# A change to a kernel

A Trainium2 kernel in Tile. Each change is traced through the code before it is run; then its result is given, and at the end why.

## The reference

~~~python
import jax, jax.numpy as jnp
from jax import lax
import numpy as np
D_MODEL = 1024
BATCH = 1
SEQ = 512
DEPTH = 1
CHUNK = 64
CONV_WIDTH = D_MODEL // 2
CONV_GROUPS = 8
CONV_K = 3
ATTN_HEADS = 8
HEAD_DIM = 64
ATTN_WIDTH = ATTN_HEADS * HEAD_DIM
N_BRANCH = 2
Q_BLOCK = 128
FFN_HIDDEN = 2816
FFN_CONV_K = 3
EPS = 1e-6
IN_SPLITS = (CONV_WIDTH, CONV_WIDTH, CONV_WIDTH, ATTN_WIDTH, ATTN_WIDTH, ATTN_WIDTH, ATTN_HEADS, N_BRANCH * D_MODEL)
IN_WIDTH = sum(IN_SPLITS)
kernel_name = "hybrid_gated_conv_fox_convffn"
def rms_norm(x, g):
    x32 = x.astype(jnp.float32)
    y = x32 * lax.rsqrt(jnp.mean(x32 * x32, axis=-1, keepdims=True) + EPS)
    return y.astype(x.dtype) * g
def causal_dwconv(x, w):
    K = w.shape[0]
    S = x.shape[1]
    xp = jnp.pad(x, ((0, 0), (K - 1, 0), (0, 0)))
    y = xp[:, K - 1:K - 1 + S, :] * w[K - 1]
    for k in range(K - 1):
        y = y + xp[:, k:k + S, :] * w[k]
    return y
def forgetting_attention(q, k, v, log_f):
    B, S, H, hd = q.shape
    scale = 1.0 / np.sqrt(hd).astype(np.float32)
    F = jnp.cumsum(log_f, axis=1).transpose(0, 2, 1)
    qh = q.transpose(0, 2, 1, 3).astype(jnp.float32) * scale
    kh = k.transpose(0, 2, 1, 3).astype(jnp.float32)
    vh = v.transpose(0, 2, 1, 3).astype(jnp.float32)
    nb = S // Q_BLOCK
    q_blocks = qh.reshape(B, H, nb, Q_BLOCK, hd).transpose(2, 0, 1, 3, 4)
    fq_blocks = F.reshape(B, H, nb, Q_BLOCK).transpose(2, 0, 1, 3)
    k_pos = jnp.arange(S)
    def one_block(args):
        q_blk, fq_blk, i = args
        q_pos = i * Q_BLOCK + jnp.arange(Q_BLOCK)
        s = jnp.einsum('bhqd,bhkd->bhqk', q_blk, kh) + fq_blk[..., None] - F[:, :, None, :]
        s = jnp.where(k_pos[None, :] <= q_pos[:, None], s, -jnp.inf)
        p = jax.nn.softmax(s, axis=-1)
        return jnp.einsum('bhqk,bhkd->bhqd', p, vh)
    o = lax.map(one_block, (q_blocks, fq_blocks, jnp.arange(nb)))
    o = o.transpose(1, 0, 3, 2, 4).reshape(B, S, H * hd)
    return o.astype(q.dtype)
def setup_inputs(seed: int = 0) -> dict:
    key = jax.random.key(seed)
    ks = jax.random.split(key, 16)
    f32 = jnp.float32
    L = DEPTH
    x = jax.random.normal(ks[0], (BATCH, SEQ, D_MODEL), f32)
    norm_mix_g = 1.0 + 0.02 * jax.random.normal(ks[1], (L, D_MODEL), f32)
    w_in = jax.random.normal(ks[2], (L, D_MODEL, IN_WIDTH), f32) * D_MODEL ** -0.5
    b_f = 2.0 + 0.5 * jax.random.normal(ks[3], (L, ATTN_HEADS), f32)
    b_gate = 0.02 * jax.random.normal(ks[4], (L, N_BRANCH * D_MODEL), f32)
    conv_mix_w = jax.random.normal(ks[5], (L, CONV_K, CONV_WIDTH), f32) * CONV_K ** -0.5
    w_out_conv = jax.random.normal(ks[6], (L, CONV_WIDTH, D_MODEL), f32) * CONV_WIDTH ** -0.5
    w_out_attn = jax.random.normal(ks[7], (L, ATTN_WIDTH, D_MODEL), f32) * ATTN_WIDTH ** -0.5
    w_o = jax.random.normal(ks[8], (L, D_MODEL, D_MODEL), f32) * D_MODEL ** -0.5
    norm_ffn_g = 1.0 + 0.02 * jax.random.normal(ks[9], (L, D_MODEL), f32)
    w_up = jax.random.normal(ks[10], (L, D_MODEL, 2 * FFN_HIDDEN), f32) * D_MODEL ** -0.5
    conv_ffn_w = jax.random.normal(ks[11], (L, FFN_CONV_K, 2 * FFN_HIDDEN), f32) * FFN_CONV_K ** -0.5
    w_down = jax.random.normal(ks[12], (L, FFN_HIDDEN, D_MODEL), f32) * FFN_HIDDEN ** -0.5
    norm_f_g = 1.0 + 0.02 * jax.random.normal(ks[13], (D_MODEL,), f32)
    return {"x": x, "norm_mix_g": norm_mix_g, "w_in": w_in, "b_f": b_f, "b_gate": b_gate,
            "conv_mix_w": conv_mix_w, "w_out_conv": w_out_conv, "w_out_attn": w_out_attn,
            "w_o": w_o, "norm_ffn_g": norm_ffn_g, "w_up": w_up, "conv_ffn_w": conv_ffn_w,
            "w_down": w_down, "norm_f_g": norm_f_g}
def reference(x, norm_mix_g, w_in, b_f, b_gate, conv_mix_w, w_out_conv, w_out_attn,
              w_o, norm_ffn_g, w_up, conv_ffn_w, w_down, norm_f_g):
    B, S, _ = x.shape
    split_idx = list(np.cumsum(IN_SPLITS)[:-1])
    for l in range(DEPTH):
        h = rms_norm(x, norm_mix_g[l])
        proj = h @ w_in[l]
        cb, cc, cin, q, k, v, f_logit, g_logit = jnp.split(proj, split_idx, axis=-1)
        u = causal_dwconv(cc * cin, conv_mix_w[l])
        y_conv = (cb * u) @ w_out_conv[l]
        log_f = jax.nn.log_sigmoid((f_logit + b_f[l]).astype(jnp.float32))
        o = forgetting_attention(q.reshape(B, S, ATTN_HEADS, HEAD_DIM),
                                 k.reshape(B, S, ATTN_HEADS, HEAD_DIM),
                                 v.reshape(B, S, ATTN_HEADS, HEAD_DIM), log_f)
        y_attn = o @ w_out_attn[l]
        gates = jax.nn.sigmoid(g_logit + b_gate[l])
        g_conv, g_attn = jnp.split(gates, 2, axis=-1)
        x = x + (g_conv * y_conv + g_attn * y_attn) @ w_o[l]
        h = rms_norm(x, norm_ffn_g[l])
        up = causal_dwconv(h @ w_up[l], conv_ffn_w[l])
        a, b = jnp.split(up, 2, axis=-1)
        x = x + (jax.nn.silu(a) * b) @ w_down[l]
    return rms_norm(x, norm_f_g)
_drawn_inputs = setup_inputs
def setup_inputs(seed=0):
    import zlib
    import numpy as np
    out = dict(_drawn_inputs(seed))
    spreads = {}
    factors = {'norm_mix_g': 2.673, 'b_gate': 8.0, 'norm_ffn_g': 11.562, 'norm_f_g': 7.506}
    for name, (base, spread) in spreads.items():
        noise = np.random.default_rng([zlib.crc32(name.encode()), seed]).standard_normal(out[name].shape)
        drawn = base * np.exp(spread * noise) if base else spread * noise
        out[name] = __import__('jax').numpy.asarray(drawn.astype(out[name].dtype))
    for name, factor in factors.items():
        out[name] = (out[name] * factor).astype(out[name].dtype)
    return out
~~~

## The kernel

This version passes the check below. Parts that the changes do not touch are left out, as marked.

~~~python
from contextlib import ExitStack
import concourse.bass as bass
import concourse.tile as tile
from concourse import mybir
from concourse.masks import make_identity
from concourse._compat import with_exitstack
F32 = mybir.dt.float32
F32R = mybir.dt.float32r
AF = mybir.ActivationFunctionType
ALU = mybir.AluOpType
P = 128
D = 1024
S = 512
KB = D // P
NT = S // P
H = 8
HD = 64
CW = 512
FFN = 2816
NP = FFN // P
EPS = 1e-6
AHEAD = 4
LOOK = 7
NRAW = AHEAD + 1
NWARM = 7
NPP = 4
NCT = 5
BIG = 1e30
PADL, PADR = 16, 120
G1, G2, GF, BG, CM, CF, BF = 0, 8, 16, 24, 40, 52, 184
ME, MO = 185, 186
NV = 187
VW = 4 * HD + H
PADW = {"h": 32, "l": 16}
PHASES = ((0, 12), (12, NP))
NG = 42
NF = 7
STEPS = (
    tuple(((i, q), (i, q + 1)) for i, q in ((0, 0), (0, 2), (1, 0), (1, 2), (0, 4), (1, 4)))
    + tuple(((i, q), (i, q + 1)) for i in (3, 2) for q in (0, 2, 4)),
    (
        ((2, 6), (2, 7)), ((2, 8), (2, 9)), ((0, 6), (0, 7)), ((2, 10), (0, 8)), ((0, 9), (0, 10)),
        ((1, 6), (1, 7)), ((1, 8), (1, 9)), ((1, 10),),
    ),
)
HELD = 2
GS = 2
NFF = len(STEPS[0]) + len(STEPS[1])
UPS = (3, 7)
NUP = NFF + 2 * (8 - GS)
PLAIN = [(m, k) for m in (6, 7) for k in range(*PHASES[1])]
PCUTS = (0, 4, 12, 20)
@with_exitstack
def block_kernel(ctx, tc, xT, vecs, wv, win, wmix, wo, wup, wst, wdp, outT):
    nc = tc.nc
    PSUM = bass.MemoryType.PSUM
    cp = ctx.enter_context(tc.tile_pool(name="cp", bufs=1))
    wp = ctx.enter_context(tc.tile_pool(name="wp", bufs=2))
    ps = ctx.enter_context(tc.tile_pool(name="ps", bufs=1, space=PSUM))
    def keep(ins):
        return tc.keep_in_program_order(ins)
    def bank(i, name):
        return ps.tile([P, S], F32, tag=f"b{i}", name=name)
    def ring(*ids):
        st = [0]
        def f(name):
            st[0] += 1
            return bank(ids[(st[0] - 1) % len(ids)], name)
        return f
    vec = cp.tile([P, NV], F32, tag="vec", name="vec")
    def col(i):
        return vec[:, i : i + 1]
    ident = cp.tile([P, P], F32, tag="ident", name="ident")
    make_identity(nc, ident)
    ones = cp.tile([P, P], F32, tag="ones", name="ones")
    nc.vector.memset(ones, 1.0)
    tbl = cp.tile([4 * H, 1], F32, tag="tbl", name="tbl")
# ... lines 78 to 81 left out
    def wi(i):
        return (f"in{i}", win[i], D)
    conv_i = [[4 + i, 8 + i, i] for i in range(4)]
    qk_i = [[12 + i, 16 + i] for i in range(4)]
    early = qk_i[0] + qk_i[1]
    late = conv_i[0] + qk_i[2] + conv_i[1] + qk_i[3] + conv_i[2] + conv_i[3] + [20, 28]
    dsp = ctx.enter_context(tc.tile_pool(name="dsp", bufs=1, space=bass.MemoryType.DRAM))
    sums = {}
    groups = [[NFF + 2 * j, NFF + 2 * j + 1] for j in range(KB - GS)]
    ngate = len(groups)
    groups += [[NUP + 2 * j, NUP + 2 * j + 1] for j in range(len(UPS))]
    nup = len(groups)
    groups += [list(range(n, min(n + 2, NFF - 1))) for n in range(0, NFF - 1, 2)] + [[NFF - 1]]
    nstep = [len(d) for d in STEPS[0] + STEPS[1]] + [2] * (2 * (KB - GS) + 2 * len(UPS))
    todo = []
    def group(i):
        ns = groups[i]
        t = dsp.tile([P, len(ns), D], F32, tag=f"sum{i}", name=f"sum{i}")
        for k, n in enumerate(ns):
            sums[n] = t[:, k, :]
        w = wst[ns[0] : ns[-1] + 1].rearrange("n p c -> p n c")
        h = nstep[ns[0]]
        w, f = ((lambda a, b, z=z: z[:, :, a * h * P // 2 : b * h * P // 2]) for z in (w, t))
        def copy(dst, src):
            return lambda: keep(nc.sync.dma_start(dst, src))
        def add(dst, src):
            return lambda: keep(nc.gpsimd.dma_start(dst, src, accum_op=ALU.add))
        return [
            copy(f(0, 4), w(6, 10)),
            add(f(0, 4), w(0, 4)),
            copy(f(4, 6), f(0, 2)),
            add(f(4, 6), w(2, 4)),
            copy(f(6, 8), f(4, 6)),
            add(f(6, 8), w(4, 6)),
        ]
    for i0, i1 in ((0, ngate), (ngate, len(groups))):
        for i in range(i0, i1, 4):
            todo += [op for ops in zip(*(group(x) for x in range(i, min(i + 4, i1)))) for op in ops]
    def tick():
        if todo:
            todo.pop(0)()
    def double(n):
        h = nstep[n]
        return [(f"P{n}", wst[n, :, : 3 * h * P], 3 * h * P), (f"F{n}", sums[n][:, : 4 * h * P], 4 * h * P)]
    def up_n(j):
        return [NUP + 2 * UPS.index(j) + d for d in range(2)]
    def gate_n(j):
        return [NFF + 2 * (j - GS) + d for d in range(2)]
    stream = [(f"v{kb}", wv[kb], S + H) for kb in range(KB)]
    stream += [wi(i) for i in early + late]
    for j in range(KB):
        if 0 < j < GS:
            stream += [wi(20 + j), wi(28 + j)]
        elif j:
            for n in gate_n(j):
                stream += double(n)
        stream.append((f"mix{j}", wmix[j], D))
    stream += [(f"wo{j}", wo[j], D) for j in range(KB)]
    n = 0
    for ph, (j0, j1) in enumerate(PHASES):
        for j in range(j0, j1):
            if j in UPS:
                for m in up_n(j):
                    stream += double(m)
            else:
                stream += [(f"up{m}", wup[m], D) for m in (2 * j, 2 * j + 1)]
        for _ in STEPS[ph]:
            stream += double(n)
            n += 1
    for c, (a, b) in enumerate(zip(PCUTS, PCUTS[1:])):
        stream.append((f"dp{c}", wdp[:, a * P : b * P], (b - a) * P))
    gs0 = [nm for nm, *_ in stream].index("mix0")
    raws, parts, order = [], [], {}
    later = []
    held = [0]
    def after_split():
        st = ExitStack()
        for ins in order.values():
            st.enter_context(tc.issue_after(ins))
        return st
    def load(upto):
        for k in range(len(raws), min(upto, len(stream) - 1) + 1):
            nm, src, ncol = stream[k]
            if held[0] == NRAW:
                return
            held[0] += 1
            raw = wp.tile([P, D], F32, tag="raw", name=f"raw_{nm}", bufs=NRAW)
            if k == 0:
                keep(nc.scalar.dma_start(raw[:, :VW], src[:, :VW]))
                keep(nc.sync.dma_start(raw[:, VW:ncol], src[:, VW:]))
            else:
                keep(nc.sync.dma_start(raw[:, :ncol], src))
            raws.append(raw[:, :ncol])
    def run_later(k, us):
        n = 0
        while n < len(later):
            if later[n][0] <= k and later[n][1] <= us + 0.1:
                us -= later[n][1]
                with after_split():
                    later.pop(n)[3]()
            elif later[n][0] <= k:
                return
            else:
                n += 1
    def flush(banks=None):
        while any(banks is None or set(w[2]) & set(banks) for w in later):
            with after_split():
                later.pop(0)[3]()
    def split(hl=None):
        k = len(parts)
        if k == len(stream):
            return
        nm, _, ncol = stream[k]
        load(k + (LOOK if k >= gs0 else AHEAD))
        if k >= gs0 and (nm[0] in "imwu" or nm[0] == "F" and int(nm[1:]) % 2):
            tick()
            if nm[0] in "m":
                tick()
        if hl is None:
            hl = []
            for x in "hl":
                if k == 0:
                    wp.tile([P, PADW[x]], F32, tag=f"pad{x}", name=f"pad_{x}")
                hl.append(wp.tile([P, D], F32R, tag=f"w{x}", name=f"w{x}_{nm}", bufs=2)[:, :ncol])
        hi, lo = hl
        raw = raws[k]
        if k < 2:
            if k:
                keep(nc.scalar.activation(hi[:, :VW], raw[:, :VW], AF.Copy))
            else:
                keep(nc.vector.tensor_copy(hi[:, :VW], raw[:, :VW]))
            keep(nc.vector.tensor_copy(hi[:, VW:], raw[:, VW:]))
        else:
            ins = nc.scalar.activation(hi, raw, AF.Copy)
            order["hi"] = ins.ins
            if k < KB:
                keep(ins)
        ins = nc.vector.tensor_sub(lo, raw, hi.bitcast(F32))
        order["lo"] = ins.ins
        if k < KB:
            keep(ins)
        held[0] -= 1
        parts.append((hi, lo))
        run_later(k, 0.45 if nm[0] in "PF" and int(nm[1:]) >= NUP else {"u": 1.7, "P": 1.6, "F": 0.75, "d": 0}.get(nm[0], 3.5))
    def chunk(name, hl=None):
        k = chunk.n
        chunk.n += 1
        assert stream[k][0] == name
        if len(parts) == k:
            split(hl)
        return parts[k]
    chunk.n = 0
    halves = [slice(0, S // 2), slice(S // 2, S)]
    def mm3(out, wh, wl, xh, xl, start, stop):
        n = out.shape[-1]
        cut = [slice(a, a + 2 * P) for a in range(0, n, 2 * P)] if n > 2 * P else [slice(0, n)]
        trio = ((wh, xh), (wl, xh), (wh, xl))
        for i, (w, x) in enumerate(trio):
            for c, cs in enumerate(cut):
                keep(nc.tensor.matmul(
                    out[:, cs], w, x[:, cs],
                    start=start and i == 0 and c == 0,
                    stop=stop and i == 2 and c == len(cut) - 1,
                ))
    def passes(prods, lead):
        todo = []
        for a, b in ((0, lead), (lead, len(prods))):
            if a == 0:
                todo += [(p, x) for p in prods[a:b] for x in (0, 2)] + [(p, 1) for p in prods[a:b]]
            else:
                todo += [(p, x) for p in prods[a:b] for x in range(3)]
        seen, left = set(), [p[1] for p, _ in todo]
        for (out, bk, wh, wl, xh, xl, opens, closes), x in todo:
            left.remove(bk)
            keep(nc.tensor.matmul(
                out, wl if x == 1 else wh, xl if x == 2 else xh,
                start=opens and bk not in seen, stop=closes and bk not in left,
            ))
            seen.add(bk)
    ex = cp.tile([P, NT + 2], F32, tag="ex", name="ex")
    nc.gpsimd.memset(ex[:, :NT], -0.5)
    eps = ex[:, NT : NT + 1]
    nc.gpsimd.memset(eps, EPS)
    PROD = (
        (1, 0, 2, 0), (2, 1, 0, 0), (6, 2, 0, 1), (0, 6, 1, 0), (3, 3, 1, 1), (5, 4, 2, 1), (4, 5, 3, 0),
    )
    def place_of(f, s_, h=2):
        c = h * (f % 3 if f < 6 else 3) + s_
        return slice(c * P, (c + 1) * P)
    def pair(ns, form, banks):
        for d, n in enumerate(ns):
            for kind in "PF":
                wh, wl = chunk(f"{kind}{n}")
# ... lines 275 to 286 left out
    def rstd_col(sums, n, bc, name):
# ... lines 288 to 294 left out
        ms = cp.tile([P, NT], F32, tag="ms", name=f"ms_{name}", bufs=2)
        if n == 2:
            nc.scalar.activation(ms[:, :n], pc[:, :n], AF.Sqrt, bias=eps, scale=1.0 / D)
            rc = cp.tile([P, NT], F32, tag="rc", name=f"rc_{name}", bufs=2)
# ... lines 299 to 301 left out
        rc = cp.tile([P, NT], F32, tag="rc", name=f"rc_{name}", bufs=2)
        nc.gpsimd.tensor_tensor(rc[:, :n], ms[:, :n], ex[:, :n], op=ALU.pow)
        return rc
    def rstd_bc(rc, n, bb, name):
        pb = bank(bb, f"pb_{name}")
        for t in range(n):
            keep(nc.tensor.matmul(
                pb[:, t * P : (t + 1) * P], rc[:, t : t + 1].to_broadcast([P, P]), ident,
                start=True, stop=True,
            ))
        return pb
    def rstd_sb(pb, name):
        rb = cp.tile([P, S], F32, tag="rb", name=f"rb_{name}")
        nc.scalar.activation(rb, pb, AF.Copy)
        return rb
    xfp = ctx.enter_context(tc.tile_pool(name="xfp", bufs=1))
    xfp.tile([P, PADL], F32, tag="pad", name="pad_xf")
    xf = xfp.tile([P, 4 * KB, 2 * P], F32R, tag="xf", name="xf")
# ... lines 320 to 324 left out
    abp = ab.enter_context(tc.tile_pool(name="abp", bufs=1))
    oth = abp.tile([P, 4, S], F32R, tag="oth", name="oth")
    otl = abp.tile([P, 4, S], F32R, tag="otl", name="otl")
    ych = abp.tile([P, 4, S], F32R, tag="ych", name="ych")
    ycl = abp.tile([P, 4, S], F32R, tag="ycl", name="ycl")
    xqs = {}
    def x_load(q):
        xqs[q] = abp.tile([P, 2, S], F32, tag="xq", name=f"xq{q}", bufs=2)
        nc.gpsimd.dma_start(xqs[q], xT[:, 2 * q : 2 * q + 2, :])
    def x_sums(q):
        x = xqs[q]
        for i in range(2):
            nc.scalar.activation(x[:, i, :], x[:, i, :], AF.Copy, scale=col(G1 + 2 * q + i))
        (t1, t3), (t4, t2) = (b11, b12), (b21, b22) = [[x[:, i, h] for h in halves] for i in range(2)]
        nc.vector.tensor_sub(t1, b11, b12)
        nc.vector.tensor_sub(t3, b22, b12)
        nc.vector.scalar_tensor_tensor(t2, t1, -1.0, b22, op0=ALU.mult, op1=ALU.subtract)
        nc.vector.scalar_tensor_tensor(t4, t2, -1.0, b21, op0=ALU.mult, op1=ALU.subtract)
    at = ExitStack()
    ap = at.enter_context(tc.tile_pool(name="ap", bufs=1, side="right"))
    def ct(name):
        return ap.tile([P, S], F32, tag="ct", name=name, bufs=NCT)
    strip = ap.tile([P, S], F32, tag="strip", name="strip")
# ... lines 348 to 357 left out
    vv = ap.tile([P, NT, 4, 2, P], F32R, tag="vv", name="vv")
# ... lines 359 to 363 left out
    def load_x(kb, cs=slice(0, S)):
        if kb == len(xs):
            if kb % 2 == 0:
                load_x.t = ap.tile([P, 2, S], F32, tag="qt" if kb < 4 else "ka", name=f"xs{kb}", bufs=2)
            xs.append(load_x.t[:, kb % 2, :])
        keep(nc.sync.dma_start(xs[kb][:, cs], xT[:, kb, cs]))
    x0 = ap.tile([P, S], F32, tag="pp", name="x0", bufs=NPP)[:, : S // 2 + KB]
# ... lines 371 to 376 left out
    def x_of(kb, cs):
        return x0[:, : S // 2] if kb == 0 and cs.start == 0 and cs.stop == S // 2 else xs[kb][:, cs]
    def g1(kb):
        return x0[:, S // 2 + kb : S // 2 + kb + 1]
    def square_x(kb):
        if kb == 0:
            for h in halves:
                keep(nc.scalar.activation(ssq[:, h], x_of(0, h), AF.Square))
            return
        sq = ap.tile([P, S], F32, tag="pp", name=f"sq{kb}", bufs=NPP)
        keep(nc.scalar.activation(sq, xs[kb], AF.Square))
        keep(nc.vector.tensor_add(ssq, ssq, sq))
# ... lines 389 to 391 left out
        def x_hi():
            for cs in cuts:
                keep(nc.scalar.activation(xgh[:, kb, cs], x_of(kb, cs), AF.Copy, scale=g1(kb)))
# ... lines 395 to 410 left out
        def vmm(t, x, w, start, stop, parts=(0, 1)):
            xt = x[:, kb, t * P : (t + 1) * P]
            if 0 in parts:
                keep(nc.tensor.matmul(pa[t][:, :VW], xt, w[:, :VW], start=start, stop=stop))
            if 1 in parts:
                keep(nc.tensor.matmul(
                    pb[t], xt, w[:, VW:], start=start and t % 2 == 0, stop=stop and t % 2 == 1
                ))
# ... lines 419 to 451 left out
    QB = [ap.tile([P, 2, S], F32R, tag=f"qb{i}", name=f"qb{i}") for i in range(2)]
    KBt = [ap.tile([P, 2, S], F32R, tag=f"kb{i}", name=f"kb{i}") for i in range(2)]
    AUX = (HD, 0)
# ... lines 455 to 459 left out
    QT, KA = {}, {}
    def put_f(dst, f0, eng):
        eng.dma_start(dst.bitcast(F32), fr[f0 : f0 + H + 1 : H, :].bitcast(F32))
    def evac_qk(pr, isq):
        def f(p):
            nm = f"{'q' if isq else 'k'}{pr}"
            t = ct(f"t_{nm}")
            if isq:
                nc.vector.scalar_tensor_tensor(t, p, -(HD ** -0.5), rb1, op0=ALU.mult, op1=ALU.mult)
            else:
                nc.vector.tensor_mul(t, p, rb1)
            a = ap.tile([P, 2, S], F32R, tag="qt" if isq else "ka", name=f"a_{nm}", bufs=2)
            b = (QB if isq else KBt)[pr % 2]
            (QT if isq else KA)[pr] = a
            af = a.bitcast(F32)
            for e in range(2):
                own, other = slice(e * HD, (e + 1) * HD), slice((1 - e) * HD, (2 - e) * HD)
                second = (b[own, e, :], a[other, e, :])
                cp2, lo = second if isq else second[::-1]
                nc.scalar.activation(a[own, e, :], t[own, :], AF.Copy)
                nc.gpsimd.tensor_scalar(cp2, t[own, :], 1.0, 0.0, op0=ALU.mult, op1=ALU.add)
                nc.vector.tensor_sub(lo, t[own, :], af[own, e, :])
                f0 = 2 * pr + e + (2 * H if isq else 0)
                r = AUX[e] + (0 if isq else 2)
                put_f(b[r : r + 2, e, :], f0, nc.scalar if pr < 2 else nc.gpsimd)
        return f
    def taps(u, z, w):
        nc.scalar.activation(u, z, AF.Copy, scale=col(w + 2))
        nc.vector.scalar_tensor_tensor(
            u[:, 1:], z[:, : S - 1], col(w + 1), u[:, 1:], op0=ALU.mult, op1=ALU.add
        )
        nc.vector.scalar_tensor_tensor(
            u[:, 2:], z[:, : S - 2], col(w), u[:, 2:], op0=ALU.mult, op1=ALU.add
        )
    cst = {}
    def evac_cc(i):
        def f(p):
            cst[i] = ct(f"cc{i}")
            nc.vector.tensor_mul(cst[i], p, rb1)
        return f
    def evac_cin(i):
        def f(p):
            z, u = ct(f"z{i}"), ct(f"u{i}")
            nc.vector.tensor_mul(z, p, rb1)
            nc.gpsimd.tensor_mul(z, z, cst[i])
            taps(u, z, CM + 3 * i)
            cst[i] = u
        return f
    def evac_cb(i):
        def f(p):
            y = ct(f"y{i}")
            nc.vector.tensor_mul(y, p, rb1)
            nc.gpsimd.tensor_mul(y, y, cst[i])
            nc.scalar.activation(ych[:, i, :], y, AF.Copy)
            nc.vector.tensor_sub(ycl[:, i, :], y, ych.bitcast(F32)[:, i, :])
        return f
    PT, PA = {}, {}
    KR = (HD + 4, P)
    def scores(pr, e, qb):
# ... lines 519 to 526 left out
        m = ap.tile([P, 4], F32, tag="m", name=f"m{pr}{e}{qb}", bufs=6)
# ... lines 528 to 530 left out
        pt = ap.tile([P, S], F32, tag="pp", name=f"pp{pr}{e}{qb}", bufs=NPP)
# ... lines 532 to 537 left out
    def transp(pr, e, qb):
        n = (qb + 1) * P
        half, r = qb // 2, qb % 2
        if r == 0:
            PT[pr, e, half] = [
                ap.tile([P, 2 * half + 2, 2 * P], F32R, tag=f"pt{x}{half}", name=f"pt{x}{pr}{e}{half}", bufs=2)
# ... lines 544 to 555 left out
    def attend(pr, half):
# ... lines 557 to 569 left out
        w = ap.tile([P, 2 * P], F32, tag="os", name=f"os{pr}{half}")
# ... lines 571 to 577 left out
    def run_all(fs):
        for f in fs:
            f()
    split()
    split()
    fr = ap.tile([4 * H, S], F32R, tag="fr", name="fr")
    zn = ap.tile([P, S], F32, tag="pp", name="zn", bufs=NPP)[:, : NT * 4 * H]
# ... lines 585 to 590 left out
    z, e, o = (ap.tile([n, S], F32, tag="pp", name=nm, bufs=NPP) for nm in ("fz", "fe", "fo"))
    def forget():
        nc.scalar.activation(e, pz[:n, :], AF.Abs, bias=bf)
        nc.scalar.activation(e, e, AF.Exp, scale=-1.0)
        nc.scalar.activation(e, e, AF.Ln, bias=1.0)
        nc.scalar.activation(tbl, e[:, :1], AF.Exp)
        nc.vector.tensor_scalar(z, pz[:n, :], bf, 0.0, op0=ALU.add, op1=ALU.min)
        nc.vector.tensor_sub(z, z, e)
        nc.gpsimd.memset(o, 1.0)
        nc.vector.tensor_tensor_scan(e, o, z, 0.0, op0=ALU.mult, op1=ALU.add)
    def forget_rows():
        hi = ap.tile([n, S], F32R, tag="ct", name="fh", bufs=NCT)
        nc.scalar.activation(hi, e, AF.Copy)
        nc.vector.tensor_sub(e, e, hi.bitcast(F32))
        nc.vector.tensor_scalar_mul(e, e, mo)
        nc.vector.scalar_tensor_tensor(fr, hi.bitcast(F32), me, e, op0=ALU.mult, op1=ALU.add)
    def evac_v(g, t):
        p = (pa, pb)[g][t]
        src = p[:, : 4 * HD].rearrange("p (a b c) -> p a b c", a=2, b=2)
        pr = slice(2 * g, 2 * g + 2)
        for e in range(2):
            own, other = (slice(x * HD, (x + 1) * HD) for x in (e, 1 - e))
            nc.scalar.activation(vv[:, t, pr, e, own], src[:, :, e, :], AF.Copy, scale=rc1[:, t : t + 1])
            nc.vector.scalar_tensor_tensor(
                vv[:, t, pr, e, other], src[:, :, e, :], rc1[:, t : t + 1],
                vv.bitcast(F32)[:, t, pr, e, own], op0=ALU.mult, op1=ALU.subtract,
            )
# ... lines 618 to 626 left out
    rb1 = rstd_sb(rstd_bc(rc1, NT, 6, "n1"), "n1")
# ... lines 628 to 642 left out
    acc, bank_s, bank_t = ring(2, 0, 1), ring(3, 4), ring(5, 6)
# ... lines 644 to 653 left out
    LT, LA = 3, 5
# ... lines 655 to 662 left out
        for _ in range(min(take, len(fill))):
# ... lines 664 to 674 left out
    acc = ring(3, 4, 5, 6, 0, 1, 2, 7)
    gx = ExitStack()
    gxp = gx.enter_context(tc.tile_pool(name="gxp", bufs=1, side="right"))
    txh = gxp.tile([P, KB // 2, 4, 2 * P], F32R, tag="txh", name="txh")
    txl = gxp.tile([P, KB // 2, 4, 2 * P], F32R, tag="txl", name="txl")
    gxp.tile([P, PADR], F32, tag="pad", name="pad_gx")
    mg = ExitStack()
    mp = mg.enter_context(tc.tile_pool(name="mp", bufs=1))
    mh = mp.tile([P, KB, S], F32R, tag="mh", name="mh")
    ml = mp.tile([P, KB, S], F32R, tag="ml", name="ml")
    def mt(name):
        return mp.tile([P, S], F32, tag="mt", name=name, bufs=7)
    def x_parts(q):
        t = xqs.pop(q).rearrange("p a (h c) -> p (a h) c", h=2)
        nc.scalar.activation(txh[:, q], t, AF.Copy)
        nc.vector.tensor_sub(txl[:, q], t, txh.bitcast(F32)[:, q])
    def x_form(q, g):
        if g < 3:
            m, h = ((0, 0), (1, 0), (1, 1))[g]
            return xgh[:, 2 * q + m, halves[h]], xgl[:, 2 * q + m, halves[h]]
        i = (0, 3, 1, 2)[g - 3]
        return txh[:, q, i, :], txl[:, q, i, :]
    def evac_gate(idx, dst):
        def f(p):
            g = mt(f"g{idx}")
            nc.vector.tensor_mul(g, p, rb1)
            nc.scalar.activation(g, g, AF.Sigmoid, bias=col(BG + idx))
            dst.append(g)
        return f
    def gate_pair(j):
        p23, p45, p16, p7 = banks = [acc(f"gs{j}{i}") for i in range(4)]
# ... lines 706 to 723 left out
    def gate_act(j, a, b):
        if len(parts) == chunk.n + 1:
            split()
        with after_split():
            nc.scalar.activation(a, a, AF.Sigmoid, bias=col(BG + j))
            nc.scalar.activation(b, b, AF.Sigmoid, bias=col(BG + 8 + j), scale=-1.0)
# ... lines 730 to 765 left out
    xp = ctx.enter_context(tc.tile_pool(name="xp", bufs=1, side="right"))
    x1d = dsp.tile([P, KB, S], F32, tag="x1d", name="x1d")
    x1h = xp.tile([P, KB, S], F32R, tag="x1h", name="x1h")
    x1l = xp.tile([P, KB * S + PADR], F32R, tag="x1l", name="x1l")[:, : KB * S]
    x1l = x1l.rearrange("p (a b) -> p a b", b=S)
    ssq2 = xp.tile([P, S], F32, tag="ssq", name="ssq2")
    def square_into(ssq, x, first, pool, name, eng):
        if first:
            nc.scalar.activation(ssq, x, AF.Square)
        else:
            sq = pool.tile([P, S], F32, tag="sq", name=name)
            nc.scalar.activation(sq, x, AF.Square)
            eng.tensor_add(ssq, ssq, sq)
    def lead(names, xh, xl, mid=None, late=None):
        w = [chunk(n) for n in names]
        p = [acc(f"p_{n}") for n in names]
        def part(i, kbs):
            for kb in kbs:
                ks = slice(kb * P, (kb + 1) * P)
                mm3(p[i], w[i][0][:, ks], w[i][1][:, ks], xh[:, kb, :], xl[:, kb, :], kb == 0, kb == KB - 1)
# ... lines 786 to 812 left out
        def t13():
            nc.vector.tensor_sub(t1, b11, b12)
            nc.vector.tensor_sub(t3, b22, b12)
        def t24():
            nc.vector.scalar_tensor_tensor(t2, t1, -1.0, b22, op0=ALU.mult, op1=ALU.subtract)
            nc.vector.scalar_tensor_tensor(t4, t2, -1.0, b21, op0=ALU.mult, op1=ALU.subtract)
        def hl():
            nc.scalar.activation(tfh[:, qs], x, AF.Copy)
            nc.vector.tensor_sub(tfl[:, qs], x, xff[:, qs])
        k = len(parts) - 1
        for n, us, f in ((1, 0.85, t13), (1, 0.85, t24), (2, 1.25, hl)):
            later.append((k + n, us, (("xf", q),), f))
    po, xr = None, []
    for j in range(KB):
# ... lines 827 to 841 left out
        if i == 0:
            xs2 = mp.tile([P, 4, 2 * P], F32, tag="xs2", name=f"xs2{q}", bufs=2)
# ... lines 844 to 846 left out
    n2 = [mp.tile([P, S], F32R, tag="s2", name=f"s2{i}", bufs=2) for i in range(2)]
    n2.append(mp.tile([P, P], F32R, tag="one", name="one"))
# ... lines 849 to 856 left out
    acc = ring(0, 1, 4, 5, 6, 7, 2, 3)
    nrm = {}
    def mid():
        pc = bank(6, "pc_n2")
        for i, x in enumerate(n2[:2]):
            for c, cs in enumerate(halves):
                keep(nc.tensor.matmul(
                    pc[:, cs], n2[2], x[:, cs], start=i + c == 0, stop=i + c == 2
                ))
        rb2 = cp.tile([P, S], F32, tag="rb", name="rb_n2")
        nc.scalar.activation(rb2, pc, AF.Sqrt, bias=eps, scale=1.0 / D)
        nc.vector.reciprocal(rb2, rb2)
        nrm["b"] = rb2
# ... lines 870 to 875 left out
    fp = ctx.enter_context(tc.tile_pool(name="fp", bufs=1))
    gh = fp.tile([P, NG, 2 * P], F32R, tag="gh", name="gh")
    gl = fp.tile([P, NG, 2 * P], F32R, tag="gl", name="gl")
    halves_of = "p (h c) -> p h c"
    ssq3 = xp.tile([P, S], F32, tag="ssq", name="ssq3")
    def place(ph, q):
        return (q - PHASES[ph][0] // 2) * (NF + ph)
    def fz(name):
        fz.n += 2
        a = 2 * KB + fz.n % (2 * KB)
        return xg[:, a : a + 2].rearrange("p h c -> p (h c)")
    fz.n = 0
    xg = x1 = None
    def x1_form(q, g):
        if g < 3:
            m, h = ((0, 0), (1, 0), (1, 1))[g]
            return x1h[:, 2 * q + m, halves[h]], x1l[:, 2 * q + m, halves[h]]
        i = 4 * q + (0, 3, 1, 2)[g - 3]
        return tfh[:, i], tfl[:, i]
    def up_pair(j):
        nonlocal xg, x1
        flush([("xf", q) for q in range(4)])
        p23, p45, p16, p7 = banks = [acc(f"us{j}{i}") for i in range(4)]
        pair(up_n(j), x1_form, banks)
        z = fp.tile([P, S], F32, tag="fu", name=f"uz{j}", bufs=3)
        u = fp.tile([P, S], F32, tag="fu", name=f"uu{j}", bufs=3)[:, : S // 2]
        lo, hi = halves
        with after_split():
            nc.scalar.activation(z[:, lo], p16[:, lo], AF.Copy)
            nc.vector.tensor_add(z[:, hi], p16[:, hi], z[:, lo])
            nc.vector.tensor_add(u, p7[:, lo], z[:, hi])
            nc.vector.tensor_add(z[:, hi], p45[:, hi], z[:, hi])
            nc.vector.tensor_add(p23, p23, z)
            p45h = p45.rearrange(halves_of, h=2)
            nc.vector.tensor_add(p45h, p45h, u.unsqueeze(1).to_broadcast([P, 2, S // 2]))
        if j == UPS[-1]:
            xg = xfp.tile([P, 4 * KB, 2 * P], F32, tag="xf", name="xg")
            x1 = xg[:, : 2 * KB].rearrange(whole, h=2)
            for a in range(0, KB, 4):
                nc.gpsimd.dma_start(x1[:, a : a + 4, :], x1d[:, a : a + 4, :])
        return p23, p45
    def up(j, rb2, pu=None):
        uu = []
        if j in UPS:
            pu = up_pair(j)
        for s_ in range(2):
            p = pu[s_] if pu else block(f"up{2 * j + s_}", x1h, x1l, True)
            z = p if j <= UPS[-1] else fz(f"fz{j}{s_}")
            if s_ and j in UPS:
                nc.vector.scalar_tensor_tensor(z, p, -1.0, rb2, op0=ALU.mult, op1=ALU.mult)
            else:
                nc.vector.tensor_mul(z, p, rb2)
            u = fp.tile([P, S], F32, tag="fu", name=f"fu{j}{s_}", bufs=3)
            taps(u, z, CF + 3 * (2 * j + s_))
            uu.append(u)
        return uu
    def glu(ph, j, uu):
        a, b = uu
        q, k = j // 2, len(parts) - 1
        g0 = place(ph, q)
        nc.scalar.activation(a, a, AF.Silu)
        if j % 2 == 0:
            ge = glu.even = fp.tile([P, 2, 2 * P], F32, tag="ge", name=f"ge{q}", bufs=2)
            keep(nc.gpsimd.tensor_mul(ge, a.rearrange(halves_of, h=2), b.rearrange(halves_of, h=2)))
            return
        flush()
        ge = glu.even
        go = fp.tile([P, 6, 2 * P], F32, tag="gr", name=f"go{q}")
        def mul(eng):
            return eng.tensor_mul(go[:, 0:2, :], a.rearrange(halves_of, h=2), b.rearrange(halves_of, h=2))
        if j + 1 < PHASES[ph][1]:
            keep(mul(nc.gpsimd))
        else:
            later.append((k + 3, 0.7, (("q", q),), lambda: mul(nc.vector)))
        b11, b12 = ge[:, 0, :], ge[:, 1, :]
        b21, b22, t1, t2, t3, t4 = (go[:, i, :] for i in range(6))
        def t13():
            nc.vector.tensor_sub(t1, b11, b12)
            nc.vector.tensor_sub(t3, b22, b12)
        def t24():
            nc.vector.scalar_tensor_tensor(t2, t1, -1.0, b22, op0=ALU.mult, op1=ALU.subtract)
            nc.vector.scalar_tensor_tensor(t4, t2, -1.0, b21, op0=ALU.mult, op1=ALU.subtract)
        def hl(src, gs):
            def f():
                nc.scalar.activation(gh[:, gs, :], src, AF.Copy)
                nc.vector.tensor_sub(gl[:, gs, :], src, gh.bitcast(F32)[:, gs, :])
            return f
        d = (2, 3, 4) if j + 1 < PHASES[ph][1] else (4, 5, 6)
        w = [(d[0], 0.85, t13), (d[0], 0.85, t24), (d[1], 0.7, hl(ge[:, : 1 + ph, :], slice(g0, g0 + 1 + NF * ph, NF)))]
        w += [(d[x > 0 and 2 or 1], 0.7, hl(go[:, x : x + 2, :], slice(g0 + 1 + x, g0 + 3 + x))) for x in (0, 4, 2)]
        for n, us, f in w:
            later.append((k + n, us, (("q", q),), f))
    th = [slice(0, 2 * P), slice(2 * P, S)]
    def split_next():
        if len(parts) == chunk.n and not stream[chunk.n][0].startswith("dp"):
            split()
    def combine(ph, i, banks, ids):
        m1, m2 = x1[:, 2 * i, :], x1[:, 2 * i + 1, :]
        p23, p45, p16, p7 = banks[0], banks[1], banks[2], banks[3][:, th[0]]
        t = {}
        def z1():
            t["z"] = fz(f"cz{ph}{i}")
            nc.scalar.activation(t["z"][:, th[0]], p16[:, th[0]], AF.Copy)
            nc.vector.tensor_add(t["z"][:, th[1]], p16[:, th[1]], t["z"][:, th[0]])
        def a1():
            nc.vector.tensor_add(m1, p23, m1)
        def u3():
            t["u"] = fz(f"cu{ph}{i}")[:, : 2 * P]
            nc.vector.tensor_add(t["u"], p7, t["z"][:, th[1]])
            nc.vector.tensor_add(m1[:, th[1]], p45[:, th[1]], m1[:, th[1]])
        def a2():
            nc.vector.tensor_sub(m2, m2, p45)
        def a3():
            nc.vector.tensor_add(m1, m1, t["z"])
        def a4():
            m2h = m2.rearrange(halves_of, h=2)
            nc.vector.tensor_sub(m2h, m2h, t["u"].unsqueeze(1).to_broadcast([P, 2, 2 * P]))
        for f, us, x in ((z1, 0.42, 2), (a1, 0.7, 0), (u3, 0.85, 3), (a2, 0.7, 1), (a3, 0.7, None), (a4, 0.7, None)):
            later.append((0, us, () if x is None else ids if x == 3 else (ids[x],), f))
        if ph == 1:
            for m in (2 * i, 2 * i + 1):
                later.append((0, 0.8, (), lambda m=m: final_square(m)))
    def final_square(m):
        y = x1[:, m, :]
        if final_square.first:
            final_square.first = False
            nc.scalar.activation(ssq3, y, AF.Square)
        else:
            sq = fp.tile([P, S], F32, tag="fu", name=f"sq3_{m}", bufs=3)
            nc.scalar.activation(sq, y, AF.Square)
            nc.vector.tensor_add(ssq3, ssq3, sq)
        scales.append(lambda: nc.scalar.activation(y, y, AF.Copy, scale=col(GF + m)))
        if not final_square.last:
            scales.pop()()
    scales = []
    final_square.first, final_square.last = True, False
    X, Y = (6, 7, 0, 1), (2, 3, 4, 5)
    open_ = {}
    def down(ph, n0):
        sets = ({0: X, 1: Y, 3: X, 2: Y}, {0: X, 2: Y, 1: Y})[ph]
        todo, wants = [], {}
        for n, d in enumerate(STEPS[ph]):
            for kind in "PF":
                prods = []
                for s_, (i, q) in enumerate(d):
                    for f, g, b, h in PROD:
                        if (f < 3) == (kind == "P"):
                            wants.setdefault(f"{kind}{n0 + n}", []).append(("q", q))
                            prods.append((place_of(f, s_, len(d)), i, place(ph, q) + g, b, h))
                todo.append((f"{kind}{n0 + n}", prods))
        users = [{(i, b) for _, i, _, b, _ in prods} for _, prods in todo]
        for n, (name, prods) in enumerate(todo):
            wh, wl = chunk(name)
            flush(wants[name])
            before = set().union(*users[:n])
            after = set().union(*users[n + 1 :])
            out = []
            for cs, i, g, b, h in prods:
                if i not in open_:
                    flush(sets[i])
                    open_[i] = [bank(x, f"dn{ph}{i}{x}") for x in sets[i]]
                out.append((
                    open_[i][b][:, th[h]], (i, b), wh[:, cs], wl[:, cs], gh[:, g, :], gl[:, g, :],
                    (i, b) not in before and (ph, i) != (1, HELD), (i, b) not in after and (ph, i) != (0, HELD),
                ))
            passes(out, len(out))
            if name[0] == "F":
                for i in sorted({i for _, i, *_ in prods}):
                    if (i, 0) not in after and (ph, i) != (0, HELD):
                        combine(ph, i, open_.pop(i), sets[i])
            split_next()
            if ph and n == 6:
                with after_split():
                    nc.scalar.activation(ex[:, NT + 1 :], eps, AF.Sqrt)
    for ph, (j0, j1) in enumerate(PHASES):
        if ph:
            flush()
            acc = ring(*X)
        for j in range(j0, j1):
            glu(ph, j, up(j, nrm["b"], None if j else pu))
        down(ph, ph * len(STEPS[0]))
    where = {}
    def fetch(c, hl=None):
        a, b = PCUTS[c], PCUTS[c + 1]
        w = chunk(f"dp{c}", hl)
        for n, mk in enumerate(PLAIN[a:b]):
            where[mk] = [x[:, n * P : (n + 1) * P] for x in w]
    SLOT = ((0, NF), (1, 2))
    kall = range(*PHASES[1])
    def plain(m, t, ks, p, opens, closes):
        for k in ks:
            while (m, k) not in where:
                fetch(plain.c)
                plain.c += 1
            wh, wl = where[m, k]
            g = place(1, k // 2) + SLOT[k % 2][t]
            mm3(p, wh, wl, gh[:, g, :], gl[:, g, :], opens and k == kall[0], closes and k == kall[-1])
    plain.c = 0
    m6 = KB - 2
    wx = fp.tile([P, 6, 2 * P], F32R, tag="gr", name="wx").rearrange("p a b -> p (a b)")
# ... lines 1076 to 1084 left out
    xlast = (gh[:, 41, :], gl[:, 41, :])
    y7 = x1[:, KB - 1, halves[1]]
    nc.scalar.activation(xlast[0], y7, AF.Copy)
    nc.vector.tensor_sub(xlast[1], y7, xlast[0].bitcast(F32))
    def plain7(m, t, ks):
        if m + t == 2 and ks[0] == kall[0]:
            for i, x in enumerate(xlast):
                keep(nc.tensor.matmul(pd[t][m], idr, x, start=i == 0, stop=False))
        plain(m6 + m, t, ks, pd[t][m], m == 0 or (t == 1 and m == 0), m == 1 or t == 1)
    def fin_sum(t, m):
        y = x1[:, m6 + m, halves[t]]
        r = y
        if m + t == 2:
# ... lines 1098 to 1100 left out
        sq = fp.tile([P, S], F32, tag="fu", name=f"sq3_{m}{t}", bufs=3)[:, : S // 2]
# ... lines 1102 to 1107 left out
    def fin_col(t, sqs):
        s_ = ssq3[:, halves[t]]
        for sq in sqs[: 2 - t]:
            nc.vector.tensor_add(s_, s_, sq)
        return rstd_col([s_, *sqs[2 - t :]], 2, 2 + t, f"n3{t}")
    def fin_out(t, rc):
        hs = halves[t]
        pb = rstd_bc(rc, 2, (1, 4)[t], f"n3{t}")[:, : S // 2]
        for g in range(4):
            y = x1[:, 2 * g : 2 * g + 2, hs]
            keep(nc.vector.tensor_mul(y, y, pb.unsqueeze(1).to_broadcast([P, 2, S // 2])))
        for g in range(4):
            keep((nc.sync, nc.scalar)[t * (g % 2)].dma_start(
                outT[:, 2 * g : 2 * g + 2, hs], x1[:, 2 * g : 2 * g + 2, hs]
            ))
    def warm_on(n):
        for i in range(n):
            keep(nc.tensor.matmul(warm_to, gh[:, i, :P], gl[:, i, :], start=True, stop=True))
# ... lines 1126 to 1143 left out
_INS = ["xT", "vecs", "wv", "win", "wmix", "wo", "wup", "wst", "wdp"]
_OUTS = [((P, KB, S), "float32")]
# ... lines 1146 to 1149 left out
    def cols(v):
        return v.reshape(-1, P).T
    def taps(w):
        return w.reshape(3, -1, P).transpose(2, 1, 0)
    def blocks(w):
        k, n = w.shape
        return w.reshape(k // P, P, n // P, P).transpose(2, 1, 0, 3).reshape(n // P, P, k)
# ... lines 1157 to 1188 left out
        wst.append(np.concatenate(w, axis=1))
# ... lines 1190 to 1216 left out
def kernel(**inputs):
# ... lines 1218 to 1225 left out
    for name in _INS:
        a = _np.ascontiguousarray(laid[name])
        arrays[f"in_{name}_dram"] = a
        args.append(nc.dram_tensor(f"in_{name}_dram", a.shape, _mybir.dt.from_np(a.dtype), kind="ExternalInput").ap())
    for i, (shape, dtype) in enumerate(_OUTS):
        dt = _mybir.dt.from_np(_np.dtype(dtype))
        args.append(nc.dram_tensor(f"out_{i}_dram", shape, dt, kind="ExternalOutput").ap())
# ... lines 1233 to 1238 left out
~~~

## The check

Each version is built for the chip and then run in the instruction-level simulator with its race detector on. The run must end, and the outputs must be finite and agree with the reference within bounds. A version can fail by a data race, a semaphore race, a deadlock, NaN or inf, wrong values, a read of memory that it has not written, or a refusal by the build. The simulator fills memory that was never written with NaN and refuses most reads of bytes that still belong to an earlier tile. Tile gives a tile its slot at its first write; tiles of one tag take their slots in the order in which the code first writes them, while other ready work may be reordered; a deadlock over slots is found when the kernel is built. The race detector takes semaphore waits and drains, with what follows from them, as order. Queue order serves between TensorE's matmuls and transposes, except in the row-tile case below; on another engine it does not order a compute instruction's write after an earlier compute instruction's read, whatever the distance. It also counts as data races, when nothing orders them, two engines on one PSUM bank and 32-partition quadrant, reads included; two matmuls from different row tiles of one tiling mode into one bank and quadrant; and two Pool instructions in which different Q7 cores both read or both write the same 16 partitions, the cores being counted from each operand's start partition. A wait on an engine's compute instruction covers its earlier compute instructions. Most reads of SBUF or PSUM bytes last written under another tensor's name are refused, padding included.

## Change 1, to the kernel above

~~~diff
--- before.py
+++ after.py
@@ -43,10 +43,9 @@
         ((1, 6), (1, 7)), ((1, 8), (1, 9)), ((1, 10),),
     ),
 )
-HELD = 2
 GS = 2
 NFF = len(STEPS[0]) + len(STEPS[1])
-UPS = (3, 7)
+UPS = (3, 7, 13, 17)
 NUP = NFF + 2 * (8 - GS)
 PLAIN = [(m, k) for m in (6, 7) for k in range(*PHASES[1])]
 PCUTS = (0, 4, 12, 20)
@@ -88,10 +87,16 @@
     dsp = ctx.enter_context(tc.tile_pool(name="dsp", bufs=1, space=bass.MemoryType.DRAM))
     sums = {}
     groups = [[NFF + 2 * j, NFF + 2 * j + 1] for j in range(KB - GS)]
-    ngate = len(groups)
-    groups += [[NUP + 2 * j, NUP + 2 * j + 1] for j in range(len(UPS))]
-    nup = len(groups)
-    groups += [list(range(n, min(n + 2, NFF - 1))) for n in range(0, NFF - 1, 2)] + [[NFF - 1]]
+    ends = [0, 4, len(groups)]
+    for (j0, j1), n0, n1 in zip(PHASES, (0, len(STEPS[0])), (len(STEPS[0]), NFF - 1)):
+        groups += [[NUP + 2 * i, NUP + 2 * i + 1] for i, j in enumerate(UPS) if j0 <= j < j1]
+        if j0:
+            ends.append(len(groups))
+        groups += [list(range(n, min(n + 2, n1))) for n in range(n0, n1, 2)]
+        if not j0:
+            ends += [ends[-1] + 4, len(groups)]
+    groups.append([NFF - 1])
+    ends += [ends[-1] + 4, len(groups)]
     nstep = [len(d) for d in STEPS[0] + STEPS[1]] + [2] * (2 * (KB - GS) + 2 * len(UPS))
     todo = []
     def group(i):
@@ -114,9 +119,8 @@
             copy(f(6, 8), f(4, 6)),
             add(f(6, 8), w(4, 6)),
         ]
-    for i0, i1 in ((0, ngate), (ngate, len(groups))):
-        for i in range(i0, i1, 4):
-            todo += [op for ops in zip(*(group(x) for x in range(i, min(i + 4, i1)))) for op in ops]
+    for i0, i1 in zip(ends, ends[1:]):
+        todo += [op for ops in zip(*map(group, range(i0, i1))) for op in ops]
     def tick():
         if todo:
             todo.pop(0)()
@@ -187,15 +191,23 @@
         while any(banks is None or set(w[2]) & set(banks) for w in later):
             with after_split():
                 later.pop(0)[3]()
+    def ticks(nm):
+        if nm[0] in "iw":
+            return 1
+        if nm[0] == "m":
+            return 2
+        if nm[0] == "u":
+            n = int(nm[2:])
+            return 2 if n >= 8 and n % 2 == 0 else 1
+        return int(nm[0] == "F" and (int(nm[1:]) % 2 == 1 or int(nm[1:]) >= NUP))
     def split(hl=None):
         k = len(parts)
         if k == len(stream):
             return
         nm, _, ncol = stream[k]
         load(k + (LOOK if k >= gs0 else AHEAD))
-        if k >= gs0 and (nm[0] in "imwu" or nm[0] == "F" and int(nm[1:]) % 2):
-            tick()
-            if nm[0] in "m":
+        if k >= gs0:
+            for _ in range(ticks(nm)):
                 tick()
         if hl is None:
             hl = []
@@ -970,31 +982,56 @@
         if len(parts) == chunk.n and not stream[chunk.n][0].startswith("dp"):
             split()
     def combine(ph, i, banks, ids):
-        m1, m2 = x1[:, 2 * i, :], x1[:, 2 * i + 1, :]
         p23, p45, p16, p7 = banks[0], banks[1], banks[2], banks[3][:, th[0]]
         t = {}
+        def tmp(name):
+            return fz(name) if ph else fp.tile([P, S], F32, tag="fu", name=name, bufs=3)
         def z1():
-            t["z"] = fz(f"cz{ph}{i}")
+            t["z"] = tmp(f"cz{ph}{i}")
             nc.scalar.activation(t["z"][:, th[0]], p16[:, th[0]], AF.Copy)
             nc.vector.tensor_add(t["z"][:, th[1]], p16[:, th[1]], t["z"][:, th[0]])
         def a1():
-            nc.vector.tensor_add(m1, p23, m1)
+            if ph:
+                t["m"] = [x1[:, m, :] for m in (2 * i, 2 * i + 1)]
+                nc.vector.tensor_add(t["m"][0], p23, t["m"][0])
+                return
+            combine.n += 1
+            if combine.n % 2:
+                m = [fp.tile([P, 2, 2 * P], F32, tag="ge", name=f"cm{i}{k}", bufs=2) for k in range(2)]
+            else:
+                g = fp.tile([P, 6, 2 * P], F32, tag="gr", name=f"cm{i}")
+                m = [g[:, 2 * k : 2 * k + 2, :] for k in range(2)]
+            t["m"] = [x.rearrange("p h c -> p (h c)") for x in m]
+            nc.vector.tensor_add(t["m"][0], p23, t["z"])
         def u3():
-            t["u"] = fz(f"cu{ph}{i}")[:, : 2 * P]
+            t["u"] = tmp(f"cu{ph}{i}")[:, : 2 * P]
             nc.vector.tensor_add(t["u"], p7, t["z"][:, th[1]])
+            m1 = t["m"][0]
             nc.vector.tensor_add(m1[:, th[1]], p45[:, th[1]], m1[:, th[1]])
+            if not ph:
+                keep(nc.gpsimd.dma_start(x1d[:, 2 * i, :], m1, accum_op=ALU.add))
         def a2():
-            nc.vector.tensor_sub(m2, m2, p45)
+            m2 = t["m"][1]
+            if ph:
+                nc.vector.tensor_sub(m2, m2, p45)
+            else:
+                nc.vector.scalar_tensor_tensor(
+                    m2.rearrange(halves_of, h=2), p45.rearrange(halves_of, h=2), -1.0,
+                    t["u"].unsqueeze(1).to_broadcast([P, 2, 2 * P]), op0=ALU.mult, op1=ALU.subtract,
+                )
+                keep(nc.gpsimd.dma_start(x1d[:, 2 * i + 1, :], m2, accum_op=ALU.add))
         def a3():
-            nc.vector.tensor_add(m1, m1, t["z"])
+            nc.vector.tensor_add(t["m"][0], t["m"][0], t["z"])
         def a4():
-            m2h = m2.rearrange(halves_of, h=2)
+            m2h = t["m"][1].rearrange(halves_of, h=2)
             nc.vector.tensor_sub(m2h, m2h, t["u"].unsqueeze(1).to_broadcast([P, 2, 2 * P]))
-        for f, us, x in ((z1, 0.42, 2), (a1, 0.7, 0), (u3, 0.85, 3), (a2, 0.7, 1), (a3, 0.7, None), (a4, 0.7, None)):
+        ops = ((z1, 0.42, 2), (a1, 0.7, 0), (u3, 0.85, 3), (a2, 0.7, 1), (a3, 0.7, None), (a4, 0.7, None))
+        for f, us, x in ops[: 6 if ph else 4]:
             later.append((0, us, () if x is None else ids if x == 3 else (ids[x],), f))
         if ph == 1:
             for m in (2 * i, 2 * i + 1):
                 later.append((0, 0.8, (), lambda m=m: final_square(m)))
+    combine.n = 0
     def final_square(m):
         y = x1[:, m, :]
         if final_square.first:
@@ -1036,12 +1073,12 @@
                     open_[i] = [bank(x, f"dn{ph}{i}{x}") for x in sets[i]]
                 out.append((
                     open_[i][b][:, th[h]], (i, b), wh[:, cs], wl[:, cs], gh[:, g, :], gl[:, g, :],
-                    (i, b) not in before and (ph, i) != (1, HELD), (i, b) not in after and (ph, i) != (0, HELD),
+                    (i, b) not in before, (i, b) not in after,
                 ))
             passes(out, len(out))
             if name[0] == "F":
                 for i in sorted({i for _, i, *_ in prods}):
-                    if (i, 0) not in after and (ph, i) != (0, HELD):
+                    if (i, 0) not in after:
                         combine(ph, i, open_.pop(i), sets[i])
             split_next()
             if ph and n == 6:
@@ -1050,7 +1087,7 @@
     for ph, (j0, j1) in enumerate(PHASES):
         if ph:
             flush()
-            acc = ring(*X)
+            acc = ring(*X, *Y)
         for j in range(j0, j1):
             glu(ph, j, up(j, nrm["b"], None if j else pu))
         down(ph, ph * len(STEPS[0]))
~~~

### Trace

1. The diff, in order:
   - `HELD` goes and `UPS` becomes (3, 7, 13, 17).
   - The order of `groups`, and the batching of `todo` through `ends`, change. These are DRAM tiles `sum{i}` filled by copies and accumulating DMAs.
   - `ticks(nm)` replaces the inline tick rule.
   - `combine` in phase 0 takes `fu`, `ge` and `gr` tiles and adds into `x1d` by Pool DMA.
   - The `start`/`stop` exceptions for the held set vanish.
   - Phase 1 uses `ring(*X, *Y)`.

2. Groups. STEPS holds 12 and 8 steps, so NFF=20 and NUP=32. The six gate groups give `ends=[0,4,6]`.
   - Phase 0 adds [32,33],[34,35] and then six groups 0..11, for 14 in all. `ends` gains 10, 14.
   - Phase 1 adds [36,37],[38,39] (16 groups, `ends` gains 16), then [12,13],[14,15],[16,17],[18] (20 groups). [19] is appended, and `ends` gains 20, 21.
   - `nstep` has 20+12+8=40 entries. Step 18 has two pairs and step 19 one, so no group mixes widths.
   - Each group has six ops, 126 in all. Every group appears exactly once in `zip(ends, ends[1:])`.

3. Is a `sum` tile ever loaded before its ops are emitted? `held[0] == NRAW` with NRAW=5 means chunk c is loaded in the split of chunk c-4, before that split ticks. `gs0`=30. Let T be the ticks made outside `split`; their callers are left out.
   - New cumulative ticks: 24 after mix7, 32 after wo7, 63 after up23 (chunk 99), 69 after F11 (123), 97 after up43 (147).
   - Needs: F32 (chunk 79) has T+35 against 57, so T≥22.
   - F4 (109) has T+64 against 81, so T≥17.
   - F36 (127) has T+68 against 95, so T≥27.
   - F12 (149) has T+93 against 117, so T≥24.
   - F19 has T+99 against 126, so T≥27.
   - F20 needs T≥19, F28 T≥20 and F38 T≥17.

4. The deciding T is hidden, so the passing version has to bound it. There, total split ticks are 84, with 82 made before F19's load. F19 needed all 114 ops, so T≥32 by then. F12 there needed 105 against 77, so T≥28. Printed phase 1 and `down` code holds no other tick. T≥32 therefore covers the new maximum of 27 with five to spare, provided the unseen ticks come before phase 1.

5. Stream against consumers. The stream puts P36,F36,P37,F37 at j=13 and P38..F39 at j=17. `up_pair` calls `pair(up_n(j), ...)`, and `up_n(13)` gives 36,37. `chunk` asserts the names, and they agree. The host rows of `wst` for 13 and 17 come from lines left out; no judgement rests on them.

6. Life of `xf`. `x1_form` reads `tfh`/`tfl` at j=13 and 17. `xg` with tag `xf` is now made at `j == UPS[-1]`, that is 17, after `pair`. Does anything use `xg` or `x1` earlier?
   - `up` uses `fz` only where `j <= UPS[-1]` fails, so from j=18.
   - `combine` at phase 0 takes `tmp` from `fu`, and `a1` touches `x1` only `if ph`.
   - `final_square` runs only at phase 1.
   No early use remains.

7. PSUM in phase 1. The ring is 6,7,0,1,2,3,4,5. j=12 takes 6,7; j=13 takes 0..3; j=14 4,5; j=15 6,7; j=16 0,1; j=17 2..5; j=18 6,7; j=21 4,5.
   - Phase 0 leaves set 3 on X and set 2 on Y. `flush()` under `if ph:` emits all their pending reads before any new tile, so each new bank waits only on earlier work.
   - For j≤17 `z = p`, so VectorE writes and ScalarE then reads that bank. These are dependent accesses to one tile and are ordered by Tile.

8. Accumulation flags. In phase 0 set 2 now closes and is popped at step 11. In phase 1 it opens afresh on Y, with `start` on the first matmul of each bank. The second half of a bank finds its bit clear and overwrites, which is the PSUM rule in the Trainium skill's page on the Partial Sum Buffer. Set 1 opens on Y at step 5, after set 2 closed at step 3, and `flush(sets[i])` emits the reads first.

9. Algebra of the phase 0 `combine`. The old result was m1 += p23 + z, upper half += p45; m2 -= p45 + u. The new one is m1 = p23+z, the upper half adds p45, then DMA add; m2 = (p45·-1) - u, then DMA add. They are equal. Does `a2` find `t["u"]`? `u3` is queued before it, and `flush` and `run_later` keep the order of ready entries. VectorE reads one PSUM tensor per op, in `a1`, `u3` and `a2`; each other tensor is SBUF, so the operands are legal.

10. Slots. Combines close in the order 0,1,3,2, so i=0 takes two `ge`, i=1 `gr`, i=3 two `ge`, i=2 `gr`.
    - Could a queued `glu` piece of q=5 still need `ge` or `gr`? Step 4 is ((0,4),(0,5)), and `flush(wants[name])` emits q=5 first; combine 0 is queued only after F4.
    - The second `ge` tile is first written in `a2`. No `glu` comes between, because phase 1 begins with `flush()`.
    - `fu` has three slots. The order is cz0, cu0, cz1, cu1, and cz0's last reader is `u3` of set 0, already emitted. No cycle appears.
    - Shapes match their tags, so space does not grow.

11. The new DRAM traffic. The Trainium skill's page on DMA warns that an accumulating DMA beside another access of the same bytes loses writes unless the semaphore is waited for. `x1d` is a pool tile: the initial store, the add into row 2i or 2i+1, and the reload at j=17 are all recorded accesses, so Tile places those waits. Each row gets one add, and rows 6 and 7 get theirs from i=3. Cast is absent (F32 both sides), and Pool is the queue that may accumulate.

12. A Pool queue cycle? The kept adds wait on VectorE work from earlier matmuls, whose `F` loads rest on Pool adds popped earlier. The reload at j=17 waits on the pair of j=17, whose loads precede it. Everything points backwards.

13. Weighing. No certain fault is found. The riskiest new access is the load of F36 from its `sum` tile, closed by `for _ in range(ticks(nm))` with the bound of step 4. Next is the reload of `x1d`, closed by the tile dependence. What remains open lies in left-out host lines. A pass is forecast.

Verdict before the run: it passes the check (chance of passing: 82 in 100).

### Result

The version passed the check.

## Why change 1 passed

A near version produced NaN or inf:

~~~text
NonfiniteError: sum14_98 has 65536 nan elements, 50%
~~~

From that version to this one (the hunks that bear on the fault; 3 others are left out):

~~~diff
--- before.py
+++ after.py
@@ -44,8 +44,7 @@
     ),
 )
-HELD = 2
 GS = 2
 NFF = len(STEPS[0]) + len(STEPS[1])
-UPS = (3, 6, 9)
+UPS = (3, 7, 13, 17)
 NUP = NFF + 2 * (8 - GS)
 PLAIN = [(m, k) for m in (6, 7) for k in range(*PHASES[1])]
@@ -89,8 +88,14 @@
     sums = {}
     groups = [[NFF + 2 * j, NFF + 2 * j + 1] for j in range(KB - GS)]
-    ngate = len(groups)
-    groups += [[NUP + 2 * j, NUP + 2 * j + 1] for j in range(len(UPS))]
-    nup = len(groups)
-    groups += [list(range(n, min(n + 2, NFF - 1))) for n in range(0, NFF - 1, 2)] + [[NFF - 1]]
+    ends = [0, 4, len(groups)]
+    for (j0, j1), n0, n1 in zip(PHASES, (0, len(STEPS[0])), (len(STEPS[0]), NFF - 1)):
+        groups += [[NUP + 2 * i, NUP + 2 * i + 1] for i, j in enumerate(UPS) if j0 <= j < j1]
+        if j0:
+            ends.append(len(groups))
+        groups += [list(range(n, min(n + 2, n1))) for n in range(n0, n1, 2)]
+        if not j0:
+            ends += [ends[-1] + 4, len(groups)]
+    groups.append([NFF - 1])
+    ends += [ends[-1] + 4, len(groups)]
     nstep = [len(d) for d in STEPS[0] + STEPS[1]] + [2] * (2 * (KB - GS) + 2 * len(UPS))
     todo = []
@@ -115,7 +120,6 @@
             add(f(6, 8), w(4, 6)),
         ]
-    for i0, i1 in ((0, ngate), (ngate, len(groups))):
-        for i in range(i0, i1, 4):
-            todo += [op for ops in zip(*(group(x) for x in range(i, min(i + 4, i1)))) for op in ops]
+    for i0, i1 in zip(ends, ends[1:]):
+        todo += [op for ops in zip(*map(group, range(i0, i1))) for op in ops]
     def tick():
         if todo:
@@ -188,4 +192,13 @@
             with after_split():
                 later.pop(0)[3]()
+    def ticks(nm):
+        if nm[0] in "iw":
+            return 1
+        if nm[0] == "m":
+            return 2
+        if nm[0] == "u":
+            n = int(nm[2:])
+            return 2 if n >= 8 and n % 2 == 0 else 1
+        return int(nm[0] == "F" and (int(nm[1:]) % 2 == 1 or int(nm[1:]) >= NUP))
     def split(hl=None):
         k = len(parts)
@@ -194,7 +207,6 @@
         nm, _, ncol = stream[k]
         load(k + (LOOK if k >= gs0 else AHEAD))
-        if k >= gs0 and (nm[0] in "imwu" or nm[0] == "F" and int(nm[1:]) % 2):
-            tick()
-            if nm[0] in "m":
+        if k >= gs0:
+            for _ in range(ticks(nm)):
                 tick()
         if hl is None:
~~~

The easiest break was the emission order of the DRAM sums. Each `F{n}` load reads `sums[n]`, and only `tick()` emits the six ops that fill it. A load emitted before its ops reads unwritten bytes.

In the near version `UPS = (3, 6, 9)`, so group 14 is [10, 11], in the batch 14 to 17 after 84 ops. Its first copy and add are ops 85 and 89; `copy(f(4, 6), f(0, 2))` is op 93. F10 loads in F8's split, after 57 split ticks (32, 21 for the ups, 4 for F1 to F7). The message says 65536 NaN, 50%: half of a 128 × 1024 read, the columns `f(4, 6)` and `f(6, 8)` fill. So the ticks outside `split` were 28 to 35. F10 is the likely reader; F11 has the same count.

In this version [10, 11] is group 13, complete at op 84. The split ticks before F10's load are 67, because `return 2 if n >= 8 and n % 2 == 0 else 1` adds ticks. The new `groups` and `ends` put the phase 0 groups ahead of those for phase 1, so op 84 suffices. With at least 28 outside ticks, 95 ops are out. The rule comes from the code and the message.

On a chip. No chip run of this version is shown, and a pass in the simulator leaves that open.

The trace in hindsight. The forecast was right. Steps 3 and 4 decided it: 32 by wo7, 63 by up23, 69 by F11, 97 by up43, and the needs 22, 17, 27, 24 and 27 all recount. 

Step 4 rested on left-out callers of `tick()`, "provided the unseen ticks come before phase 1". The passing kernel shows T≥32 only at F19, and T≥26 at F10. The near run puts 28 or more before phase 1, above the 27 that F36 needs, assuming those left-out lines are alike.

The host rows of step 5 and the initial `x1d` store of step 11 are also left out; the simulator pass settles both for the simulator. No second fault was named.

To carry over. When a change adds or reorders ops that are emitted by a tick count, count for each consumer the ops needed against the ticks made before its load is emitted, including the load-ahead distance.
